# A change to a kernel

A Trainium2 kernel in raw Bass. Each change is traced through the code before it is run; then its result is given, and at the end why.

## The inputs

From the reference program:

~~~python
D_MODEL = 1024
BATCH = 1
SEQ = 512
DEPTH = 1
A_HEADS = 4
A_QK_DIM = 64
A_V_DIM = 128
A_WIDTH = A_HEADS * A_V_DIM
B_WIDTH = 512
B_CONV = 3
C_HEADDIM = 64
C_WIDTH = 512
C_HEADS = C_WIDTH // C_HEADDIM
C_GROUPS = 2
C_HPG = C_HEADS // C_GROUPS
C_STATE = 128
C_CONV = 4
C_CONV_CH = C_WIDTH + 2 * C_GROUPS * C_STATE
DT_MIN = 1e-3
DT_MAX = 1e-1
D_HEADS = 4
D_HEAD_DIM = 128
D_WIDTH = D_HEADS * D_HEAD_DIM
Q_BLOCK = 128
N_BRANCH = 4
BRANCH_WIDTH = 512
CHUNK = 64
D_FF = 2816
FFN_CONV = 3
EPS = 1e-6
NEG = -1e30
SPLITS = (A_HEADS * A_QK_DIM, A_HEADS * A_QK_DIM, A_WIDTH, A_WIDTH, A_HEADS, A_HEADS,
          B_WIDTH, B_WIDTH, B_WIDTH,
          C_WIDTH, C_CONV_CH, C_HEADS,
          D_WIDTH, D_WIDTH, D_WIDTH,
          N_BRANCH * D_MODEL)
P_IN = sum(SPLITS)
SPLIT_POINTS = tuple(int(v) for v in np.cumsum(SPLITS)[:-1])
kernel_name = 'hybrid_gated_mlstm_shortconv_ssd_stickbreak'
_drawn_inputs = setup_inputs
def setup_inputs(seed: int = 0) -> dict:
    key = jax.random.key(seed)
    ks = jax.random.split(key, 22)
    f32 = jnp.float32
    def nrm(k, shape, scale):
        return jax.random.normal(k, shape, f32) * scale
    def gain(k, shape):
        return 1.0 + 0.1 * jax.random.normal(k, shape, f32)
    dt0 = jnp.exp(jax.random.uniform(ks[9], (DEPTH, C_HEADS), f32, math.log(DT_MIN), math.log(DT_MAX)))
    return {
        'x': nrm(ks[0], (BATCH, SEQ, D_MODEL), 1.0),
        'mix_norm_g': gain(ks[1], (DEPTH, D_MODEL)),
        'w_in': nrm(ks[2], (DEPTH, D_MODEL, P_IN), D_MODEL ** -0.5),
        'a_igate_b': nrm(ks[3], (DEPTH, A_HEADS), 0.1),
        'a_fgate_b': jnp.linspace(3.0, 6.0, A_HEADS, dtype=f32)[None, :] + nrm(ks[4], (DEPTH, A_HEADS), 0.1),
        'a_norm_g': gain(ks[5], (DEPTH, A_WIDTH)),
        'b_conv_w': nrm(ks[6], (DEPTH, B_CONV, B_WIDTH), B_CONV ** -0.5),
        'c_conv_w': nrm(ks[7], (DEPTH, C_CONV, C_CONV_CH), C_CONV ** -0.5),
        'c_conv_b': nrm(ks[8], (DEPTH, C_CONV_CH), 0.02),
        'c_dt_bias': jnp.log(jnp.expm1(dt0)),
        'c_a_log': jnp.log(jax.random.uniform(ks[10], (DEPTH, C_HEADS), f32, 1.0, 16.0)),
        'c_d_skip': gain(ks[11], (DEPTH, C_HEADS)),
        'c_norm_g': gain(ks[12], (DEPTH, C_WIDTH)),
        'w_lift': nrm(ks[13], (DEPTH, N_BRANCH, BRANCH_WIDTH, D_MODEL), BRANCH_WIDTH ** -0.5),
        'w_out': nrm(ks[14], (DEPTH, D_MODEL, D_MODEL), D_MODEL ** -0.5),
        'ffn_norm_g': gain(ks[15], (DEPTH, D_MODEL)),
        'w_up': nrm(ks[16], (DEPTH, D_MODEL, 2 * D_FF), D_MODEL ** -0.5),
        'ffn_conv_w': nrm(ks[17], (DEPTH, FFN_CONV, 2 * D_FF), FFN_CONV ** -0.5),
        'ffn_conv_b': nrm(ks[18], (DEPTH, 2 * D_FF), 0.02),
        'w_down': nrm(ks[19], (DEPTH, D_FF, D_MODEL), D_FF ** -0.5),
        'final_norm_g': gain(ks[20], (D_MODEL,)),
    }
def setup_inputs(seed=0):
    import zlib
    import numpy as np
    out = dict(_drawn_inputs(seed))
    spreads = {}
    factors = {'a_igate_b': 8.0, 'c_conv_b': 5.022, 'ffn_conv_b': 4.88}
    for name, (base, spread) in spreads.items():
        noise = np.random.default_rng([zlib.crc32(name.encode()), seed]).standard_normal(out[name].shape)
        drawn = base * np.exp(spread * noise) if base else spread * noise
        out[name] = jnp.asarray(drawn.astype(out[name].dtype))
    for name, factor in factors.items():
        out[name] = (out[name] * factor).astype(out[name].dtype)
    return out
~~~

## The kernel

This version passes the check below. Parts that the changes do not touch are left out, as marked.

~~~python
from contextlib import ExitStack
import numpy as np
import concourse.bass as bass
from concourse import mybir
ALU = mybir.AluOpType
ACT = mybir.ActivationFunctionType
F32 = mybir.dt.float32
F32R = mybir.dt.float32r
P = 128
T = 512
D = 1024
KD = D // P
FF = 2816
NFF = FF // P
NB = T // P
BLK_W = [T - P * j for j in range(NB)]
BLK_O = [sum(BLK_W[:j]) for j in range(NB)]
PACK = sum(BLK_W)
EPS = 1e-6
NEG = -1e30
LINE = 512
NCOL = 4
A_HEADS, C_HEADS, D_HEADS = 4, 8, 4
A_SCALE = 64 ** -0.5
D_SCALE = 128 ** -0.5
U_DQ, U_DK, U_DV = 0, 4, 8
U_SMALL = 12
U_AQ, U_AK, U_AV, U_AO = 13, 15, 17, 21
U_XBC, U_GL_D, U_Z, U_B = 25, 33, 45, 49
U_GL_A, U_GL_B, U_GL_C = 61, 73, 85
U_OUT = 97
U_UP = U_OUT + KD
U_DOWN = U_UP + 2 * NFF
N_STREAM = U_DOWN
DOWN_K = [6, 6, 5, 5]
DOWN_K0 = [0, 6, 12, 17]
N_UNITS = U_DOWN + 4 * KD
RING = 4
GL = {U_GL_D: 0, U_GL_A: 1, U_GL_B: 0, U_GL_C: 1}
D_AT = [12 + 4 * h for h in range(D_HEADS)]
A_AT = [33 + 4 * h for h in range(A_HEADS)]
C_T = 52
C_AT = [C_T + 2 + 5 * (h // 2) + 2 * (h % 2) for h in range(C_HEADS)]
C_Y = [C_AT[2 * p + 1] + 2 for p in range(4)]
C_SQ = C_Y[3] + 2
V_MIX, V_FFN, V_FIN, V_AG = 0, 8, 16, 24
V_BCW, V_CCW, V_CCB, V_CNG, V_DSK = 28, 40, 72, 80, 84
V_FCW = 88
N_VEC = V_FCW + 4 * 2 * NFF
def front_tiles():
    made = {}
# ... lines 52 to 64 left out
def build(nc, w_stream, w_down, xT, vecs, rowsm, outT):
# ... lines 66 to 74 left out
    PEEL = 4
# ... lines 76 to 82 left out
    UPS = 2 * NFF - PEEL
    DOWN_READ = DVE0 + UPS
    DOWN_BANK = [(TILES0 + BANK0 + q) % 4 for q in range(2)]
    TH = T // 2
    def toks(e):
        return slice(e * TH, e * TH + TH)
    def gb(o):
        return GB[bank_of[o]]
    ctx = ExitStack()
    base = 16512
    def at(name, shape, dt, offset):
        return nc.alloc_sbuf_tensor_at(name, shape, dt, offset=offset)
    class Map:
        def __init__(self, offset):
            self.at = offset
        def put(self, name, shape, dt=F32):
            size = 4 * int(np.prod(shape[1:]))
            t = at(name, shape, dt, self.at)
            self.at += (size + 31) // 32 * 32
            return t
# ... lines 103 to 122 left out
    m.at = base + (m.at - base + LINE - 1) // LINE * LINE
# ... lines 124 to 128 left out
    m.at = G0 + 3 * 4 * 4 * T
    t0 = m.put("t0", [P, PACK])
# ... lines 131 to 133 left out
    ak = m.put("ak", [P, 2, T])
    av = m.put("av", [P, NB, T])
    ao = m.put("ao", [P, 4, T])
    C0 = m.at
# ... lines 138 to 141 left out
    enb = m.put("enb", [P, T])
    m.at += 4 * T
    Y1 = m.at
    y_hi1 = m.put("y_hi1", [P, 4, T], F32R)
    y_lo1 = m.put("y_lo1", [P, 4, T], F32R)
    assert m.at <= 229344, m.at
    y_hi, y_lo = (y_hi0, y_hi1), (y_lo0, y_lo1)
    g = Map(G0)
    dq, dk, dv = (g.put(n, [P, 4, T]) for n in ("dq", "dk", "dv"))
    x_in = at("x_in", [P, KD, T], F32, C0 + 4 * 4 * T)
    aq = at("aq", [P, A_HEADS, T], F32, C0)
    g = Map(Y1)
    negm = g.put("negm", [P, T])
    g_sp = g.put("g_sp", [40, T])
    g_ab = g.put("g_ab", [40, T])
    g_x = g.put("g_x", [40, T])
    g_row = g.put("g_row", [P, T])
    g_nm = g.put("g_nm", [4, 2, T])
    g_i = g.put("g_i", [4, T])
    g = Map(C0 + 4 * 4 * T)
    a_run = g.put("a_run", [40, PACK])
    g_one = g.put("g_one", [40, T])
    g_b = g.put("g_b", [40, T])
    sp_hi = g.put("sp_hi", [P, PACK], F32R)
    g_in = g.put("g_in", [P, T])
    assert g.at <= C0 + 12 * 4 * T
# ... lines 168 to 180 left out
    H_LO = g.at
# ... lines 182 to 187 left out
    GB = [ctx.enter_context(nc.psum_tensor(f"gb{i}", [P, T], F32)) for i in range(4)]
    X = [ctx.enter_context(nc.psum_tensor(f"xb{i}", [P, T], F32)) for i in range(4)]
    O_LAST, O_SUM = (GB[DOWN_BANK[1]], X[1]), (X[0], X[2])
    scr = nc.dram_tensor("scr_rows", [8, T], F32).ap()
    scr_x = nc.dram_tensor("scr_x", [P, KD, T], F32).ap()
    scr_a = nc.dram_tensor("scr_a", [8, PACK], F32).ap()
    names = """raw0 raw1 raw2 raw3 x0 x1 x2 x3 x4 x5 x6 x7 vec_loaded rsm_loaded built filled masks masks_r
        hi_ready lo_ready unit_done psum_read_dve psum_read_act act_own dve_own
        xg_hi xg_ready n1_sqr n1_acc n1_sum n1_rstd n1_xn n1_hi xn_ready
        merged_put merged_hi merged_ready
        d_scores d_masked d_soft_in d_soft d_sp_hi d_sp_lo d_suffix d_expo d_weights d_out d_hi d_lo
        g_sel g_sum g_split g_log g_rows g_en g_trans g_cols rows_out a_out
        a_nm a_en a_arg a_dec a_scores a_w a_wsum a_numden a_h a_sq a_sum a_rstd a_y a_hi a_lo
        b_hi b_lo x_tap z_made
        c_trans c_xdt c_cb c_cbm c_abc c_arg c_dec c_w c_y c_z c_sq c_acc c_sum c_rstd c_fin c_hi c_lo
        x_again x1_out x1_back wo_hi wo_xg_ready wo_sq wo_acc n2_sum n2_rstd
        f_tap f_tap1 f_conv f_silu f_h f_hi f_lo o_sq o_gain o_acc o_last o_sum o_rstd o_fin o_fin_pool
        out_stored""".split()
    S = {n: ctx.enter_context(nc.semaphore(n)) for n in names}
    block = ctx.enter_context(nc.Block())
    FIN_POOL = (2, 5, 7)
    FIN_DVE = (0, 1, 3, 4, 6)
    def gain(v, k):
        return vec[:, v + k:v + k + 1]
    def mg(k):
        return (y_hi0[:, k, :], y_lo0[:, k, :]) if k < 4 else (xn_hi[:, k, :], xn_lo[:, k, :])
    def x1g(k):
        return (xn_hi[:, k, :], xn_lo[:, k, :]) if k < 4 else (y_hi1[:, k - 4, :], y_lo1[:, k - 4, :])
    def merged_at(s):
        return {U_GL_C + 4: (0, 1), U_GL_C + 7: (2, 3), U_OUT - 1: (4, 5), U_OUT: (6, 7)}.get(s, ())
    def blk(j):
        return slice(BLK_O[j], BLK_O[j] + BLK_W[j])
    def diag(j):
        return slice(BLK_O[j], BLK_O[j] + P)
    @block.sync
    def _(sp):
        for k in range(KD):
            sp.dma_start(x_in[:, k, :], xT[:, k, :]).then_inc(S[f"x{k}"], 16)
            for r in {0: (0, 1), KD - 1: (2, 3)}.get(k, ()):
                sp.dma_start(raw[:, r, :], w_stream[r]).then_inc(S[f"raw{r}"], 16)
        with sp.Fori(1, U_DOWN // RING) as i:
            for r in range(RING):
# ... lines 230 to 248 left out
    def _(pool):
# ... lines 250 to 269 left out
        pool.affine_select(out=ident[:], in_=ident[:], compare_op=ALU.not_equal, fill=1.0, base=0,
                           pattern=[[-1, P]], channel_multiplier=1).then_inc(S["masks"], 1)
        pool.affine_select(out=tri[:], in_=tri[:], compare_op=ALU.is_ge, fill=0.0, base=0,
                           pattern=[[-1, P]], channel_multiplier=1).then_inc(S["masks"], 1)
        pool.affine_select(out=causal[:], in_=causal[:], compare_op=ALU.is_ge, fill=0.0, base=0,
                           pattern=[[1, P]], channel_multiplier=-1).then_inc(S["masks"], 1)
        pool.wait_ge(S["unit_done"], U_DV)
        pool.memset(negm[:], 0.0).then_inc(S["filled"], 1)
        pool.memset(g_x[:], 0.0).then_inc(S["masks"], 1)
        pool.memset(g_row[:], 0.0).then_inc(S["masks"], 1)
        for h in range(A_HEADS):
            z0 = 64 * (1 - h % 2)
            pool.wait_ge(S["masks"], 5 + h)
            pool.memset(aq[z0:z0 + 64, h, :], 0.0).then_inc(S["masks"], 1)
        pool.wait_ge(S["masks"], 9)
        pool.wait_ge(S["filled"], 4)
        pool.affine_select(out=negm[:], in_=negm[:], compare_op=ALU.is_ge, fill=NEG, base=-1,
                           pattern=[[1, T]], channel_multiplier=-1).then_inc(S["masks"], 1)
        pool.wait_ge(S["unit_done"], U_SMALL + 1)
        pool.memset(g_one[:], 1.0).then_inc(S["masks"], 1)
        pool.wait_ge(S["g_rows"], 1)
        pool.wait_ge(S["g_en"], 1)
        pool.dma_start(scr.rearrange("(w h) t -> h w t", h=4), g_nm[:, :, :]).then_inc(S["rows_out"], 16)
        pool.dma_start(scr_a, a_run[32:40, :]).then_inc(S["a_out"], 16)
        pool.wait_ge(S["rows_out"], 16)
        pool.wait_ge(S["a_out"], 16)
        for h in range(A_HEADS):
            if h:
                pool.wait_ge(S["a_arg"], 4 * h)
            pool.dma_start(nmb[:], scr[h:h + 1, :].to_broadcast([P, T])).then_inc(S["a_nm"], 16)
            if h:
                pool.wait_ge(S["a_h"], h)
            pool.dma_start(enb[:], scr[4 + h:5 + h, :].to_broadcast([P, T])).then_inc(S["a_en"], 16)
        for h in range(C_HEADS):
            if h:
                pool.wait_ge(S["c_arg"], 4 * h)
            else:
                pool.wait_ge(S["a_y"], 2 * A_HEADS)
            pool.dma_start(abc[:], scr_a[h:h + 1, :].to_broadcast([P, PACK])).then_inc(S["c_abc"], 16)
        pool.wait_ge(S["c_lo"], 4)
        pool.dma_start(x1[:], xT).then_inc(S["x_again"], 16)
# ... lines 311 to 321 left out
    def _(pe):
        def gemm(out, r, c0, rhs, ks, kk0=0, kstep=1, first=True, last_=True):
            for n, k in enumerate(ks):
                lo, hi = c0 + n * P, c0 + n * P + P
                for q, (w, x) in enumerate(((w_hi, 0), (w_hi, 1), (w_lo, 0))):
                    ins = pe.matmul(out, w[:, r, lo:hi], rhs(k)[x], start=(first and n == 0 and q == 0),
                                    stop=(last_ and n == len(ks) - 1 and q == 2))
            return ins
        def xn(k):
            return xn_hi[:, k, :], xn_lo[:, k, :]
        def xg(k):
            return y_hi[k // 4][:, k % 4, :], y_lo[k // 4][:, k % 4, :]
        def bank_free(o):
            before = [p for p in range(o) if bank_of[p] == bank_of[o]]
            if before:
                who, n = order[before[-1]]
                pe.wait_ge(S[f"psum_read_{who}"], n)
# ... lines 339 to 361 left out
                def yk(k):
                    return y_hi[s][:, k, :], y_lo[s][:, k, :]
# ... lines 364 to 386 left out
        for u in range(U_OUT):
# ... lines 388 to 395 left out
            if u == 2:
                pe.wait_ge(S["n1_acc"], KD)
                pe.wait_ge(S["built"], 3)
                pe.matmul(X[0][:, :], ones[:], stg[:, 0, :], start=True, stop=True).then_inc(S["n1_sum"], 1)
            if u == U_SMALL + 1:
                pe.wait_ge(S["g_sel"], 1)
                pe.wait_ge(S["psum_read_dve"], order[first_tile[U_SMALL]][1])
                pe.matmul(GB[3][0:96, :], sel[:], g_in[:], start=True, stop=True).then_inc(S["g_sum"], 1)
            if u == 22:
                pe.wait_ge(S["g_rows"], 1)
                pe.wait_ge(S["d_lo"], 2)
                for j in range(NB):
                    ins = pe.transpose(GB[3][:, j * P:j * P + P], g_row[:, j * P:j * P + P], ident[:])
                ins.then_inc(S["g_trans"], 1)
            if u in D_AT:
                h = D_AT.index(u)
                if h == 0:
                    pe.wait_ge(S["masks"], 10)
                    pe.wait_ge(S["psum_read_dve"], order[first_tile[U_DV] - 1][1])
                else:
                    pe.wait_ge(S["d_expo"], h)
                for j in range(NB):
                    ins = pe.matmul(X[j][:, 0:BLK_W[j]], dk[:, h, j * P:j * P + P], dq[:, h, j * P:T],
                                    start=True, stop=True)
                    ins.then_inc(S["d_scores"], 1)
            if u - 4 in D_AT:
                h = D_AT.index(u - 4)
                if h:
                    pe.wait_ge(S["d_lo"], h)
                else:
                    pe.wait_ge(S["g_split"], 1)
                    pe.wait_ge(S["psum_read_dve"], order[first_tile[U_SMALL] - 1][1])
# ... lines 428 to 434 left out
            if u - 3 in D_AT:
                h = D_AT.index(u - 3)
                if h == 0:
                    pe.wait_ge(S["masks_r"], 2)
                pe.wait_ge(S["d_sp_lo"], h + 1)
                for j in range(NB):
                    for jj in range(j, NB):
                        for part in (sp_hi, sp_lo):
                            ins = pe.matmul(X[j][:, P * (jj - j):BLK_W[j]], (tri_r if jj == j else ones_r)[:],
                                            part[:, blk(jj)], start=(jj == j and part is sp_hi),
                                            stop=(jj == NB - 1 and part is sp_lo), skip_group_check=True)
                    ins.then_inc(S["d_suffix"], 1)
            if u in A_AT:
                h = A_AT.index(u)
                if h == 0:
                    pe.wait_ge(S["d_expo"], 4)
                    pe.wait_ge(S["psum_read_dve"], order[first_tile[U_AO] - 1][1])
                else:
                    pe.wait_ge(S["a_h"], h)
                for j in range(NB):
                    ins = pe.matmul(X[j][:, 0:BLK_W[j]], ak[:, h // 2, j * P:j * P + P],
                                    aq[:, h, j * P:T], start=True, stop=True)
                    ins.then_inc(S["a_scores"], 1)
            if u - 2 in A_AT:
                h = A_AT.index(u - 2)
                pe.wait_ge(S["a_w"], h + 1)
                for j in range(NB):
                    pe.matmul(X[0][:, j * P:T], av[:, j, h * P:h * P + P], t0[:, blk(j)], start=(j == 0),
                              stop=(j == NB - 1), skip_group_check=True)
                pe.wait_ge(S["a_wsum"], h + 1)
                ins = pe.matmul(X[1][:, :], ones[:], stg[:, 0, :], start=True, stop=True)
                ins.then_inc(S["a_numden"], 1)
            if u - 4 in A_AT:
                h = A_AT.index(u - 4)
                pe.wait_ge(S["a_sq"], h + 1)
                if h == 0:
                    pe.wait_ge(S["d_lo"], 4)
                else:
                    pe.wait_ge(S["a_rstd"], h)
                pe.matmul(GB[3][:, :], ones[:], t1[:, T:2 * T], start=True, stop=True).then_inc(S["a_sum"], 1)
            if u == C_T:
                pe.wait_ge(S["z_made"], 8)
                pe.wait_ge(S["a_h"], 4)
                for b in range(NB):
                    for c in range(4):
# ... lines 480 to 502 left out
            if u == C_SQ + 2:
                pe.wait_ge(S["c_acc"], 1)
                pe.wait_ge(S["a_rstd"], 4)
                pe.matmul(GB[3][:, :], ones[:], t0[:, 0:T], start=True, stop=True).then_inc(S["c_sum"], 1)
        for u in range(U_OUT, U_UP):
            pe.wait_ge(S["lo_ready"], u + 1)
# ... lines 509 to 514 left out
        for u in range(U_UP, U_UP + PEEL):
            pe.wait_ge(S["lo_ready"], u + 1)
            bank_free(first_tile[u])
            for k in range(KD):
                if u == U_UP:
                    pe.wait_ge(S["wo_xg_ready"], k + 1)
                    if k == KD - 1:
                        pe.wait_ge(S["wo_acc"], KD)
                        pe.matmul(X[0][:, :], ones[:], f_ac[:], start=True, stop=True).then_inc(S["n2_sum"], 1)
                ins = gemm(gb(first_tile[u])[:, :], u % RING, k * P, x1g, [k], first=(k == 0), last_=(k == KD - 1))
            ins.then_inc(S["unit_done"], 1)
# ... lines 526 to 531 left out
        def hk(k):
            return h_hi[:, k, :], h_lo[:, k, :]
        def down(i, t):
            for q in range(4):
                pe.wait_ge(S["lo_ready"], U_DOWN + 8 * i + 4 * t + q + 1)
                if q == 0:
                    pe.wait_ge(S["psum_read_dve"], DOWN_READ - 1 + 2 * i + t)
                if t == 0:
                    pe.wait_ge(S["f_lo"], DOWN_K0[q] + DOWN_K[q])
                gemm(GB[DOWN_BANK[t]][:, :], (U_DOWN + q) % RING, 0, hk, range(DOWN_K0[q], DOWN_K0[q] + DOWN_K[q]),
                     first=(q == 0), last_=(q == 3)).then_inc(S["unit_done"], 1)
# ... lines 543 to 546 left out
        def last_sum(e):
            pe.wait_ge(S["o_acc"], KD - 1)
            pe.matmul(O_SUM[e][:, 0:TH], ones[:], f_ac[:, toks(e)], start=True, stop=False)
            pe.wait_ge(S["o_sq"], KD + e)
            pe.matmul(O_SUM[e][:, 0:TH], ones[:], f_sq[:, toks(e)], start=False, stop=True).then_inc(S["o_sum"], 1)
        for e in range(2):
            def hk_half(k):
                return h_hi[:, k, toks(e)], h_lo[:, k, toks(e)]
# ... lines 555 to 565 left out
    def _(act):
        own = [0]
        EXP_LN, SIGMOID, SILU = "natural_log_exp_and_others", "sigmoid_and_others", "silu_and_others"
        loaded = [None]
        def table(name):
            if loaded[0] != name:
                act.preload_act_table_set(name)
                loaded[0] = name
        def link(ins):
            own[0] = own[0] + 1
            ins.then_inc(S["act_own"], 1)
            act.wait_ge(S["act_own"], own[0])
        def hi(u, r, rep, n=1024):
            act.wait_ge(S[f"raw{r}"], 16 * rep + 16)
            act.activation(w_hi[:, r, 0:n], raw[:, r, 0:n], ACT.Copy).then_inc(S["hi_ready"], 1)
        def rstd(out, summed, n):
            table(EXP_LN)
            link(act.activation(out, summed, ACT.Ln, bias=cst[:, 1:2], scale=1.0 / n))
            return act.activation(out, out, ACT.Exp, scale=-0.5)
# ... lines 585 to 587 left out
        def square(k):
            if k >= 2:
                act.wait_ge(S["n1_acc"], k - 1)
            act.activation((nmb, enb)[k % 2][:], x_in[:, k, :], ACT.Square).then_inc(S["n1_sqr"], 1)
# ... lines 592 to 607 left out
        def evac(u):
            if made[u][0] == 0:
                return
            o = first_tile[u]
            ps = gb(o)
            if U_AO <= u < U_AO + 4:
                table(SIGMOID)
                act.activation(ao[:, u - U_AO, :], ps[:, :], ACT.Sigmoid).then_inc(S["psum_read_act"], 1)
            elif U_Z <= u < U_Z + 4:
                if u == U_Z:
                    act.wait_ge(S["a_scores"], NB * A_HEADS)
                table(SILU)
                act.activation(zy[:, u - U_Z, :], ps[:, :], ACT.Silu).then_inc(S["psum_read_act"], 1)
            elif U_XBC <= u < U_XBC + 8:
                c = u - U_XBC
                if c == 0:
                    act.wait_ge(S["a_out"], 16)
                    act.wait_ge(S["psum_read_dve"], order[first_tile[U_DV]][1])
                if c >= 2:
                    act.wait_ge(S["z_made"], c - 1)
                table(SILU)
                act.activation(stg[:, c % 2, :], ps[:, :], ACT.Identity, bias=vec[:, V_CCB + c:V_CCB + c + 1],
                               scale=vec[:, V_CCW + 4 * c + 3:V_CCW + 4 * c + 4]).then_inc(S["x_tap"], 1)
                for b in (c - 1, c) if c == 7 else (c - 1,) if c else ():
# ... lines 632 to 635 left out
            for g in GL:
                if g <= u < g + 12 and (u - g) % 3 < 2:
                    n = list(GL).index(g) * 4 + (u - g) // 3
                    if n == 0:
                        act.wait_ge(S["d_lo"], 4)
                    q = (u - g) % 3
                    table(SIGMOID)
                    if 1 <= n < 5:
                        act.wait_ge(S["psum_read_dve"], order[first_tile[U_GL_D + 3 * (n - 1) + 2] + q][1])
                    elif n >= 5:
                        act.wait_ge(S["merged_put"], 2 * (n - 5) + q + 1)
                    act.activation(gate[:, q, :], ps[:, :], ACT.Sigmoid).then_inc(S["psum_read_act"], 1)
        for u in range(U_OUT):
            act.wait_ge(S["unit_done"], u + 1)
            hi(u + RING, u % RING, (u + RING) // RING)
            s = u + 1
            if s - 4 in D_AT:
                h = D_AT.index(s - 4)
                table(EXP_LN)
                act.wait_ge(S["d_expo"], h + 1)
                act.activation(t1[:], t0[:], ACT.Exp).then_inc(S["d_weights"], 1)
            evac(u)
            if 2 <= u < 2 + KD // 2:
# ... lines 659 to 662 left out
            if s == 9:
                act.wait_ge(S["masks"], 3)
                act.activation(tri_r[:], tri[:], ACT.Copy).then_inc(S["masks_r"], 1)
                act.activation(ones_r[:], ones[:], ACT.Copy).then_inc(S["masks_r"], 1)
            if s - 5 in D_AT:
                h = D_AT.index(s - 5)
                act.wait_ge(S["d_out"], h + 1)
                act.activation(y_hi[0][:, h, :], GB[3][:, :], ACT.Copy).then_inc(S["d_hi"], 1)
            if s - 1 in D_AT:
                h = D_AT.index(s - 1)
# ... lines 673 to 679 left out
            if s - 2 in D_AT:
                h = D_AT.index(s - 2)
                act.wait_ge(S["d_soft"], h + 1)
                act.activation(sp_hi[:], t1[:], ACT.Copy).then_inc(S["d_sp_hi"], 1)
            if s == 15:
                table(EXP_LN)
                act.wait_ge(S["g_split"], 1)
                link(act.activation(g_ab[:], g_x[:], ACT.Abs))
                link(act.activation(g_ab[:], g_ab[:], ACT.Exp, scale=-1.0))
                act.activation(g_ab[:], g_ab[:], ACT.Ln, bias=cst[0:40, 0:1]).then_inc(S["g_log"], 1)
                act.activation(rsm[32:40, 3:4], rsm[32:40, 2:3], ACT.Exp).then_inc(S["g_log"], 1)
            if s == 20:
                table(EXP_LN)
                act.wait_ge(S["g_rows"], 1)
                act.activation(g_nm[:, 1, :], g_nm[:, 1, :], ACT.Exp).then_inc(S["g_en"], 1)
            if s in A_AT:
                h = A_AT.index(s)
                table(EXP_LN)
                act.wait_ge(S["a_arg"], 4 * (h + 1))
                act.activation(t0[:], t0[:], ACT.Exp).then_inc(S["a_dec"], 1)
            if s - 4 in A_AT:
                h = A_AT.index(s - 4)
                act.wait_ge(S["a_h"], h + 1)
                act.activation(t1[:, T:2 * T], t1[:, 0:T], ACT.Square).then_inc(S["a_sq"], 1)
            if s - 5 in A_AT:
                h = A_AT.index(s - 5)
                table(EXP_LN)
                act.wait_ge(S["a_sum"], h + 1)
                link(act.activation(t1[:, T:2 * T], GB[3][:, :], ACT.Ln,
                                    bias=cst[:, 1:2], scale=1.0 / P))
                act.activation(t1[:, T:2 * T], t1[:, T:2 * T], ACT.Exp, scale=-0.5).then_inc(S["a_rstd"], 1)
            if s - 6 in A_AT:
                h = A_AT.index(s - 6)
                act.wait_ge(S["a_y"], 2 * h + 2)
                act.activation(y_hi[1][:, h, :], t1[:, 0:T], ACT.Copy).then_inc(S["a_hi"], 1)
            if U_B <= s - 1 < U_B + 12 and (s - 1 - U_B) % 3 == 2:
                c = (s - 1 - U_B) // 3
                act.wait_ge(S["psum_read_dve"], order[first_tile[U_B + 3 * c + 2]][1])
                if c == 0:
                    act.wait_ge(S["unit_done"], U_GL_D + 12)
                act.activation(y_hi[0][:, c, :], stg[:, 1, :], ACT.Copy).then_inc(S["b_hi"], 1)
            if s in C_AT:
                h = C_AT.index(s)
# ... lines 723 to 733 left out
            if s == C_SQ + 3:
                act.wait_ge(S["c_sum"], 1)
                rstd(t1[:, 0:T], GB[3][:, :], T).then_inc(S["c_rstd"], 1)
            if s == C_SQ + 5:
                act.wait_ge(S["unit_done"], U_GL_A + 12)
                for c in range(4):
                    act.wait_ge(S["c_fin"], 5 + c)
                    act.activation(y_hi[1][:, c, :], zy[:, c, :], ACT.Copy).then_inc(S["c_hi"], 1)
            for k in merged_at(s):
                act.wait_ge(S["merged_put"], 2 * KD + k + 1)
                act.activation(mg(k)[0], merged[:, k, :], ACT.Copy).then_inc(S["merged_hi"], 1)
        for k in range(KD):
            u = U_OUT + k
# ... lines 747 to 753 left out
        for q in range(PEEL):
# ... lines 755 to 769 left out
            if side == 1:
                act.wait_ge(S["f_conv"], q)
                act.activation(f_si[:], f_cv[:, half, 0, :], ACT.Silu).then_inc(S["f_silu"], 1)
                act.wait_ge(S["f_h"], half + 1)
                act.activation(h_hi[:, half, :], f_cv[:, half, 1, :], ACT.Copy).then_inc(S["f_hi"], 1)
        def hi_loop(u, r, i, n=1024):
            act.wait_ge(S["unit_done"], u + 1)
            hi(0, r, i, n)
        with act.Fori(0, UPS // 4) as i:
            for q in range(4):
# ... lines 780 to 785 left out
                if side == 1:
                    act.wait_ge(S["f_conv"], tile)
                    act.activation(f_si[:], f_cv[:, half, 0, :], ACT.Silu).then_inc(S["f_silu"], 1)
                    act.wait_ge(S["f_h"], pair + 1)
                    act.activation(h_hi[:, pair, :], f_cv[:, half, 1, :], ACT.Copy).then_inc(S["f_hi"], 1)
        def down(i, t):
            for q in range(4):
                hi_loop(U_DOWN + 8 * i + 4 * t + q, (U_DOWN + q) % RING,
                        (U_DOWN + q + RING) // RING + 2 * i + t, DOWN_K[q] * P)
            act.wait_ge(S["psum_read_dve"], DOWN_READ + 2 * i + t + 1)
            act.activation(f_sq[:], x2[:, 2 * i + t, :], ACT.Square).then_inc(S["o_sq"], 1)
            act.activation(x2[:, 2 * i + t, :], x2[:, 2 * i + t, :], ACT.Identity,
                           scale=fin_g[:, 2 * i + t, :]).then_inc(S["o_gain"], 1)
            act.wait_ge(S["o_acc"], 2 * i + t + 1)
# ... lines 800 to 812 left out
    def _(dve):
        own = [0]
        def link(ins):
            own[0] = own[0] + 1
            ins.then_inc(S["dve_own"], 1)
            dve.wait_ge(S["dve_own"], own[0])
        def lo(u, r, n=1024):
            dve.wait_ge(S["hi_ready"], u + 1)
            dve.tensor_tensor(w_lo[:, r, 0:n], raw[:, r, 0:n], w_hi[:, r, 0:n].bitcast(F32), ALU.subtract)\
                .then_inc(S["lo_ready"], 1)
        def small_gain(u, r):
            dve.wait_ge(S["hi_ready"], u + 1)
            dve.tensor_tensor(w_small[:], raw[:, r, :].rearrange("p (k c) -> p k c", k=KD)[:, :, 0:P // NCOL],
                              vec[:, V_MIX:V_MIX + KD].unsqueeze(2).to_broadcast([P, KD, P // NCOL]), ALU.mult)\
                .then_inc(S["lo_ready"], 1)
        def split_lo(out, x, high):
            return dve.tensor_tensor(out, x, high.bitcast(F32), ALU.subtract)
        def split_gain(out, x, v, k, high):
            return dve.scalar_tensor_tensor(out=out, in0=x, scalar=gain(v, k), in1=high.bitcast(F32),
                                            op0=ALU.mult, op1=ALU.subtract)
# ... lines 833 to 842 left out
        def evac(u):
# ... lines 844 to 847 left out
            ps = gb(o)
            def read(ins):
                ins.then_inc(S["psum_read_dve"], 1)
            if u < U_DK:
                if u == 0:
                    dve.wait_ge(S["n1_rstd"], 1)
                read(dve.scalar_tensor_tensor(out=dq[:, u, :], in0=ps[:, :], scalar=D_SCALE, in1=stg[:, 1, :],
                                              op0=ALU.mult, op1=ALU.mult))
            elif u < U_DV:
                read(dve.tensor_tensor(dk[:, u - U_DK, :], ps[:, :], stg[:, 1, :], ALU.mult))
            elif u < U_DV + 4 or U_AV <= u < U_AV + 4:
                dst, c = (dv, (u - U_DV) // 2) if u < U_DV + 4 else (av, (u - U_AV) // 2)
                for q in range(2):
                    read(dve.tensor_copy(dst[:, 2 * q:2 * q + 2, 256 * c:256 * c + 256],
                                         gb(o + q)[:, :].rearrange("p (b c) -> p b c", b=2)))
            elif u == U_SMALL:
                read(dve.tensor_copy(g_in[:], ps[:, :]))
            elif U_AQ <= u < U_AK:
                dve.wait_ge(S["masks"], 9)
                for q in range(2):
                    z0 = 64 * q
                    ins = dve.tensor_scalar(aq[z0:z0 + 64, 2 * (u - U_AQ) + q, :], ps[z0:z0 + 64, :], A_SCALE,
                                            None, ALU.mult)
                read(ins)
            elif U_AK <= u < U_AV:
                read(dve.tensor_copy(ak[:, u - U_AK, :], ps[:, :]))
            elif U_XBC <= u < U_XBC + 8:
                c = u - U_XBC
                w = stg[:, c % 2, :]
                dve.wait_ge(S["x_tap"], c + 1)
                for back in (1, 2, 3):
                    tap = V_CCW + 4 * c + 3 - back
                    ins = dve.scalar_tensor_tensor(out=w[:, back:T], in0=ps[:, 0:T - back],
                                                   scalar=vec[:, tap:tap + 1], in1=w[:, back:T],
                                                   op0=ALU.mult, op1=ALU.add)
# ... lines 883 to 885 left out
            elif U_B <= u < U_B + 12:
                c, what = (u - U_B) // 3, (u - U_B) % 3
                if what == 0:
                    if c == 0:
                        dve.wait_ge(S["a_numden"], 4)
                    read(dve.tensor_copy(stg[:, 0, :], ps[:, :]))
                elif what == 1:
# ... lines 893 to 906 left out
            for g in GL:
                if g <= u < g + 12 and (u - g) % 3 == 2:
                    b = list(GL).index(g)
                    t = (u - g) // 3
                    for q in range(2):
# ... lines 912 to 918 left out
                        else:
                            dve.tensor_tensor(gt, ps[:, :], gt, ALU.mult).then_inc(S["psum_read_dve"], 1)
                            dve.wait_ge(S["psum_read_dve"], order[o + q][1])
                            if b >= 2:
# ... lines 923 to 925 left out
        for u in range(U_OUT):
# ... lines 927 to 933 left out
            if s - 4 in D_AT:
                h = D_AT.index(s - 4)
                for j in range(NB):
                    dve.wait_ge(S["d_suffix"], NB * h + j + 1)
                    ins = dve.tensor_tensor(t0[:, blk(j)], t0[:, blk(j)], X[j][:, 0:BLK_W[j]], ALU.subtract)
                ins.then_inc(S["d_expo"], 1)
            evac(u)
            if 2 <= u < 2 + KD // 2:
                for k in (2 * u - 4, 2 * u - 3):
                    dve.wait_ge(S["n1_hi"], k + 1)
                    split_gain(xn_lo[:, k, :], x_in[:, k, :], V_MIX, k, xn_hi[:, k, :]).then_inc(S["xn_ready"], 1)
            if s - 1 in D_AT:
                h = D_AT.index(s - 1)
                if h == 0:
                    dve.wait_ge(S["masks"], 10)
                if h:
                    dve.wait_ge(S["d_weights"], h)
                for j in range(NB):
                    dve.wait_ge(S["d_scores"], NB * h + j + 1)
                    ins = dve.tensor_tensor(t0[:, blk(j)], X[j][:, 0:BLK_W[j]], negm[:, 0:BLK_W[j]], ALU.add)
                ins.then_inc(S["d_masked"], 1)
            if s - 2 in D_AT:
                h = D_AT.index(s - 2)
                dve.wait_ge(S["d_soft_in"], h + 1)
                dve.scalar_tensor_tensor(out=t1[:], in0=t0[:], scalar=0.0, in1=t1[:], op0=ALU.max,
                                         op1=ALU.add).then_inc(S["d_soft"], 1)
                dve.wait_ge(S["d_sp_hi"], h + 1)
                split_lo(sp_lo[:], t1[:], sp_hi[:]).then_inc(S["d_sp_lo"], 1)
            if s - 5 in D_AT:
                h = D_AT.index(s - 5)
                dve.wait_ge(S["d_hi"], h + 1)
                split_lo(y_lo[0][:, h, :], GB[3][:, :], y_hi[0][:, h, :]).then_inc(S["d_lo"], 1)
            if s == 9:
                dve.wait_ge(S["masks"], 3)
                link(dve.memset(sel[:], 0.0))
                rows = ident[:].rearrange("p (c r) -> p r c", c=NCOL)
# ... lines 970 to 974 left out
            if s == 14:
                dve.wait_ge(S["masks"], 5)
                dve.wait_ge(S["rsm_loaded"], 16)
                dve.wait_ge(S["g_sum"], 1)
                ps = GB[3]
                link(dve.tensor_scalar(g_i[:], ps[0:4, :], rsm[0:4, 0:1], None, ALU.add))
                link(dve.tensor_scalar(g_x[0:4, :], ps[32:36, :], rsm[0:4, 1:2], -1.0, ALU.add, ALU.mult))
                dve.tensor_scalar(g_x[32:40, :], ps[64:72, :], rsm[32:40, 1:2], None, ALU.add)\
                    .then_inc(S["g_split"], 1)
            if s == 15:
                dve.wait_ge(S["g_log"], 2)
                dve.wait_ge(S["masks"], 11)
                link(dve.scalar_tensor_tensor(out=g_sp[:], in0=g_x[:], scalar=0.0, in1=g_ab[:], op0=ALU.max,
                                              op1=ALU.add))
                link(dve.tensor_tensor_scan(g_b[0:4, :], g_one[0:4, :], g_sp[0:4, :], 0.0, ALU.mult, ALU.add))
            if s == 17:
                link(dve.tensor_tensor(g_row[0:4, :], g_i[:], g_b[0:4, :], ALU.add))
                link(dve.tensor_tensor_scan(g_i[:], g_row[0:4, :], g_row[0:4, :], 0.0, ALU.max, ALU.max))
                link(dve.tensor_scalar(g_b[32:40, :], g_sp[32:40, :], rsm[32:40, 3:4], -1.0, ALU.mult, ALU.mult))
                link(dve.tensor_scalar(g_nm[:, 0, :], g_i[:], -1.0, None, ALU.mult))
                link(dve.tensor_tensor(g_nm[:, 1, :], g_b[0:4, :], g_i[:], ALU.subtract))
                link(dve.tensor_copy(g_row[32:40, :], g_sp[32:40, :]))
# ... lines 997 to 1010 left out
            if s in A_AT:
                h = A_AT.index(s)
                dve.wait_ge(S["a_nm"], 16 * (h + 1))
                if h:
                    dve.wait_ge(S["a_numden"], h)
                else:
                    dve.wait_ge(S["d_weights"], 4)
                for j in range(NB):
                    dve.tensor_scalar(t0[:, blk(j)], nmb[:, j * P:T], colT[:, j, h:h + 1], 0.0, ALU.add,
                                      ALU.min).then_inc(S["a_arg"], 1)
            if s - 1 in A_AT:
                h = A_AT.index(s - 1)
                dve.wait_ge(S["a_dec"], h + 1)
                if h == 0:
                    dve.wait_ge(S["z_made"], 8)
                for j in range(NB):
                    dve.wait_ge(S["a_scores"], NB * h + j + 1)
                    ins = dve.tensor_tensor(t0[:, blk(j)], t0[:, blk(j)], X[j][:, 0:BLK_W[j]], ALU.mult)
                link(ins)
                for j in range(NB):
                    ins = dve.tensor_tensor(t0[:, diag(j)], t0[:, diag(j)], causal[:], ALU.mult)
                ins.then_inc(S["a_w"], 1)
                dve.wait_ge(S["a_w"], h + 1)
                link(dve.tensor_copy(stg[:, 0, 0:P], t0[:, 0:P]))
                link(dve.tensor_tensor(stg[:, 0, P:T], t0[:, P:T], t0[:, blk(1)], ALU.add))
                link(dve.tensor_tensor(stg[:, 0, 2 * P:T], stg[:, 0, 2 * P:T], t0[:, blk(2)], ALU.add))
                dve.tensor_tensor(stg[:, 0, 3 * P:T], stg[:, 0, 3 * P:T], t0[:, blk(3)], ALU.add)\
                    .then_inc(S["a_wsum"], 1)
            if s - 3 in A_AT:
                h = A_AT.index(s - 3)
                dve.wait_ge(S["a_numden"], h + 1)
                dve.wait_ge(S["a_en"], 16 * (h + 1))
                if h:
                    dve.wait_ge(S["a_lo"], h)
                else:
                    dve.wait_ge(S["d_out"], 4)
# ... lines 1047 to 1049 left out
                link(dve.reciprocal(t1[:, T:2 * T], t1[:, T:2 * T]))
                dve.tensor_tensor(t1[:, 0:T], X[0][:, :], t1[:, T:2 * T], ALU.mult).then_inc(S["a_h"], 1)
            if s - 5 in A_AT:
                h = A_AT.index(s - 5)
                dve.wait_ge(S["a_rstd"], h + 1)
                dve.wait_ge(S["psum_read_act"], order[first_tile[U_AO + 3]][1])
                dve.scalar_tensor_tensor(out=t1[:, 0:T], in0=t1[:, 0:T], scalar=vec[:, V_AG + h:V_AG + h + 1],
                                         in1=t1[:, T:2 * T], op0=ALU.mult, op1=ALU.mult).then_inc(S["a_y"], 1)
                dve.wait_ge(S["a_y"], 2 * h + 1)
                dve.tensor_tensor(t1[:, 0:T], t1[:, 0:T], ao[:, h, :], ALU.mult).then_inc(S["a_y"], 1)
            if s - 6 in A_AT:
                h = A_AT.index(s - 6)
                dve.wait_ge(S["a_hi"], h + 1)
                split_lo(y_lo[1][:, h, :], t1[:, 0:T], y_hi[1][:, h, :]).then_inc(S["a_lo"], 1)
            if U_B <= s - 1 < U_B + 12 and (s - 1 - U_B) % 3 == 2:
                c = (s - 1 - U_B) // 3
                dve.wait_ge(S["b_hi"], c + 1)
                split_lo(y_lo[0][:, c, :], stg[:, 1, :], y_hi[0][:, c, :]).then_inc(S["b_lo"], 1)
            if s - 1 == C_T:
                dve.wait_ge(S["a_lo"], 4)
                for b in range(NB):
                    dve.wait_ge(S["c_trans"], b + 1)
# ... lines 1072 to 1111 left out
            if s == C_SQ + 1:
                dve.wait_ge(S["c_sq"], 4)
                link(dve.tensor_tensor(t0[:, 0:T], t0[:, 0:T], t0[:, T:2 * T], ALU.add))
                link(dve.tensor_tensor(t0[:, 0:T], t0[:, 0:T], t1[:, 0:T], ALU.add))
                dve.tensor_tensor(t0[:, 0:T], t0[:, 0:T], t1[:, T:2 * T], ALU.add).then_inc(S["c_acc"], 1)
            if s == C_SQ + 4:
                dve.wait_ge(S["c_rstd"], 1)
# ... lines 1119 to 1169 left out
        def up(i, q):
# ... lines 1171 to 1174 left out
            dve.wait_ge(S["f_conv"], tile)
            dve.tensor_tensor(f_sq[:], ps[:, :], f_rs[:], ALU.mult).then_inc(S["psum_read_dve"], 1)
            lo(U_UP + PEEL + RING + 4 * i + q, (U_UP + q) % RING)
            dve.wait_ge(S["f_tap"], tile + 1)
# ... lines 1179 to 1189 left out
        EARLY = (X1_FREE - PEEL // 2) // 2
# ... lines 1191 to 1199 left out
        def down(i, t):
            k = 2 * i + t
            for q in range(4):
                lo(U_DOWN + RING + 4 * k + q, (U_DOWN + q) % RING, DOWN_K[q] * P)
            dve.wait_ge(S["unit_done"], U_DOWN + 4 * k + 4)
            dve.tensor_tensor(x2[:, k, :], GB[DOWN_BANK[t]][:, :], x2[:, k, :], ALU.add)\
                .then_inc(S["psum_read_dve"], 1)
            dve.wait_ge(S["o_sq"], k + 1)
            dve.tensor_tensor(f_ac[:], f_ac[:], f_sq[:], ALU.add).then_inc(S["o_acc"], 1)
            dve.wait_ge(S["o_acc"], k + 1)
# ... lines 1210 to 1225 left out
    def slabs(w):
        k, n = w.shape
        return np.ascontiguousarray(w.reshape(k // P, P, n).transpose(1, 0, 2)).reshape(P, -1)
    c = np.cumsum([0, 256, 256, 512, 512, 4, 4, 512, 512, 512, 512, 1024, 8, 512, 512, 512, 4096])
    (aq, ak, av, ao, ai, af, bb, bc, bx, cz, cx, cdt, sq, sk, sv, gt) = [w_in[:, c[n]:c[n + 1]] for n in range(16)]
    stream = np.zeros((N_STREAM, P, 1024), np.float32)
    def put(u, w, width=P):
        for n in range(w.shape[1] // width):
            stream[u + n] = slabs(w[:, n * width:(n + 1) * width])
    def put_tokens(u, w):
        for n in range(2):
            s = slabs(w[:, 256 * n:256 * n + 256])
            stream[u + 2 * n], stream[u + 2 * n + 1] = s[:, :1024], s[:, 1024:]
# ... lines 1239 to 1265 left out
    def cols(v):
        v = v.reshape(-1, v.shape[-1] // P, P)
        return v.transpose(2, 1, 0)
# ... lines 1269 to 1282 left out
    rows = np.zeros((40, 4), np.float32)
# ... lines 1284 to 1289 left out
def kernel(**inputs):
    import concourse.bacc as bacc
    from concourse.bass_utils import run_bass_kernel_spmd
    nc = bacc.Bacc("TRN2", target_bir_lowering=False, num_devices=1)
    arrays = lay_out(inputs)
    aps = [nc.dram_tensor(n, a.shape, mybir.dt.from_np(a.dtype), kind="ExternalInput").ap()
           for n, a in arrays.items()]
    out = nc.dram_tensor("outT", (P, KD, T), F32, kind="ExternalOutput").ap()
    build(nc, *aps, out)
    r = run_bass_kernel_spmd(nc, [arrays], core_ids=[0])
    got = r.results[0]["outT"]
    return np.ascontiguousarray(got.transpose(2, 1, 0)).reshape(1, T, D)
~~~

## The check

Each version is built for the chip and then run in the instruction-level simulator with its race detector on. The run must end, and the outputs must be finite and agree with the reference within bounds. A version can fail by a data race, a semaphore race, a deadlock, NaN or inf, wrong values, a read of memory that it has not written, or a refusal by the build. The simulator fills memory that was never written with NaN and refuses most reads of bytes that still belong to an earlier tile. The race detector takes semaphore waits and drains, with what follows from them, as order. Queue order serves between TensorE's matmuls and transposes, except in the row-tile case below; on another engine it does not order a compute instruction's write after an earlier compute instruction's read, whatever the distance. It also counts as data races, when nothing orders them, two engines on one PSUM bank and 32-partition quadrant, reads included; two matmuls from different row tiles of one tiling mode into one bank and quadrant; and two Pool instructions in which different Q7 cores both read or both write the same 16 partitions, the cores being counted from each operand's start partition. A wait on an engine's compute instruction covers its earlier compute instructions. Most reads of SBUF or PSUM bytes last written under another tensor's name are refused, padding included.

## Change 1, to the kernel above

~~~diff
--- before.py
+++ after.py
@@ -39,6 +39,7 @@
 GL = {U_GL_D: 0, U_GL_A: 1, U_GL_B: 0, U_GL_C: 1}
 D_AT = [12 + 4 * h for h in range(D_HEADS)]
 A_AT = [33 + 4 * h for h in range(A_HEADS)]
+A_PAIR = [A_AT[0], A_AT[2] - 1]
 C_T = 52
 C_AT = [C_T + 2 + 5 * (h // 2) + 2 * (h % 2) for h in range(C_HEADS)]
 C_Y = [C_AT[2 * p + 1] + 2 for p in range(4)]
@@ -149,7 +150,10 @@
     g = Map(G0)
     dq, dk, dv = (g.put(n, [P, 4, T]) for n in ("dq", "dk", "dv"))
     x_in = at("x_in", [P, KD, T], F32, C0 + 4 * 4 * T)
-    aq = at("aq", [P, A_HEADS, T], F32, C0)
+    aq = at("aq", [P, A_HEADS // 2, T], F32, C0)
+    sc_0 = at("sc_0", [P, 2 * T], F32, C0 + 2 * 4 * T)
+    sc_1 = at("sc_1", [P, T], F32, C0 + 16 * 4 * T)
+    assert C0 + 17 * 4 * T <= Y1
     g = Map(Y1)
     negm = g.put("negm", [P, T])
     g_sp = g.put("g_sp", [40, T])
@@ -197,7 +201,7 @@
         merged_put merged_hi merged_ready
         d_scores d_masked d_soft_in d_soft d_sp_hi d_sp_lo d_suffix d_expo d_weights d_out d_hi d_lo
         g_sel g_sum g_split g_log g_rows g_en g_trans g_cols rows_out a_out
-        a_nm a_en a_arg a_dec a_scores a_w a_wsum a_numden a_h a_sq a_sum a_rstd a_y a_hi a_lo
+        a_nm a_en a_arg a_dec a_scores a_kept a_w a_wsum a_numden a_h a_sq a_sum a_rstd a_y a_hi a_lo
         b_hi b_lo x_tap z_made
         c_trans c_xdt c_cb c_cbm c_abc c_arg c_dec c_w c_y c_z c_sq c_acc c_sum c_rstd c_fin c_hi c_lo
         x_again x1_out x1_back wo_hi wo_xg_ready wo_sq wo_acc n2_sum n2_rstd
@@ -217,6 +221,11 @@
         return {U_GL_C + 4: (0, 1), U_GL_C + 7: (2, 3), U_OUT - 1: (4, 5), U_OUT: (6, 7)}.get(s, ())
     def blk(j):
         return slice(BLK_O[j], BLK_O[j] + BLK_W[j])
+    def odd_scores(j):
+        return (GB[3][:, :], X[3][:, P:T], X[2][:, 2 * P:T], X[1][:, 3 * P:T])[j]
+    def odd_kept(j):
+        return sc_0[:, 0:T] if j == 0 else sc_0[:, T:T + BLK_W[1]] if j == 1 else \
+            sc_1[:, BLK_O[j] - BLK_O[2]:BLK_O[j] - BLK_O[2] + BLK_W[j]]
     def diag(j):
         return slice(BLK_O[j], BLK_O[j] + P)
     @block.sync
@@ -277,11 +286,7 @@
         pool.memset(negm[:], 0.0).then_inc(S["filled"], 1)
         pool.memset(g_x[:], 0.0).then_inc(S["masks"], 1)
         pool.memset(g_row[:], 0.0).then_inc(S["masks"], 1)
-        for h in range(A_HEADS):
-            z0 = 64 * (1 - h % 2)
-            pool.wait_ge(S["masks"], 5 + h)
-            pool.memset(aq[z0:z0 + 64, h, :], 0.0).then_inc(S["masks"], 1)
-        pool.wait_ge(S["masks"], 9)
+        pool.wait_ge(S["masks"], 5)
         pool.wait_ge(S["filled"], 4)
         pool.affine_select(out=negm[:], in_=negm[:], compare_op=ALU.is_ge, fill=NEG, base=-1,
                            pattern=[[1, T]], channel_multiplier=-1).then_inc(S["masks"], 1)
@@ -410,7 +415,7 @@
             if u in D_AT:
                 h = D_AT.index(u)
                 if h == 0:
-                    pe.wait_ge(S["masks"], 10)
+                    pe.wait_ge(S["masks"], 6)
                     pe.wait_ge(S["psum_read_dve"], order[first_tile[U_DV] - 1][1])
                 else:
                     pe.wait_ge(S["d_expo"], h)
@@ -444,20 +449,26 @@
                                             part[:, blk(jj)], start=(jj == j and part is sp_hi),
                                             stop=(jj == NB - 1 and part is sp_lo), skip_group_check=True)
                     ins.then_inc(S["d_suffix"], 1)
-            if u in A_AT:
-                h = A_AT.index(u)
-                if h == 0:
+            if u in A_PAIR:
+                g = A_PAIR.index(u)
+                if g == 0:
                     pe.wait_ge(S["d_expo"], 4)
+                    pe.wait_ge(S["d_lo"], 4)
                     pe.wait_ge(S["psum_read_dve"], order[first_tile[U_AO] - 1][1])
                 else:
-                    pe.wait_ge(S["a_h"], h)
-                for j in range(NB):
-                    ins = pe.matmul(X[j][:, 0:BLK_W[j]], ak[:, h // 2, j * P:j * P + P],
-                                    aq[:, h, j * P:T], start=True, stop=True)
-                    ins.then_inc(S["a_scores"], 1)
+                    pe.wait_ge(S["a_h"], 2)
+                    pe.wait_ge(S["a_rstd"], 1)
+                for q, j in ((0, 0), (1, 0), (0, 1), (1, 1), (0, 2), (1, 3), (1, 2), (0, 3)):
+                    rows = slice(64 * q, 64 * q + 64)
+                    out = X[j][:, 0:BLK_W[j]] if q == 0 else odd_scores(j)
+                    ins = pe.matmul(out, ak[rows, g, j * P:j * P + P], aq[rows, g, j * P:T], start=True, stop=True,
+                                    skip_group_check=True)
+                ins.then_inc(S["a_scores"], 1)
             if u - 2 in A_AT:
                 h = A_AT.index(u - 2)
                 pe.wait_ge(S["a_w"], h + 1)
+                if h % 2 == 0:
+                    pe.wait_ge(S["a_kept"], NB * (h // 2 + 1))
                 for j in range(NB):
                     pe.matmul(X[0][:, j * P:T], av[:, j, h * P:h * P + P], t0[:, blk(j)], start=(j == 0),
                               stop=(j == NB - 1), skip_group_check=True)
@@ -615,7 +626,8 @@
                 act.activation(ao[:, u - U_AO, :], ps[:, :], ACT.Sigmoid).then_inc(S["psum_read_act"], 1)
             elif U_Z <= u < U_Z + 4:
                 if u == U_Z:
-                    act.wait_ge(S["a_scores"], NB * A_HEADS)
+                    act.wait_ge(S["a_scores"], 2)
+                    act.wait_ge(S["a_w"], A_HEADS)
                 table(SILU)
                 act.activation(zy[:, u - U_Z, :], ps[:, :], ACT.Silu).then_inc(S["psum_read_act"], 1)
             elif U_XBC <= u < U_XBC + 8:
@@ -692,6 +704,13 @@
                 table(EXP_LN)
                 act.wait_ge(S["g_rows"], 1)
                 act.activation(g_nm[:, 1, :], g_nm[:, 1, :], ACT.Exp).then_inc(S["g_en"], 1)
+            if u in A_PAIR:
+                g = A_PAIR.index(u)
+                act.wait_ge(S["a_scores"], g + 1)
+                if g == 1:
+                    act.wait_ge(S["a_w"], 2)
+                for j in range(NB):
+                    act.activation(odd_kept(j), odd_scores(j), ACT.Copy).then_inc(S["a_kept"], 1)
             if s in A_AT:
                 h = A_AT.index(s)
                 table(EXP_LN)
@@ -863,12 +882,7 @@
             elif u == U_SMALL:
                 read(dve.tensor_copy(g_in[:], ps[:, :]))
             elif U_AQ <= u < U_AK:
-                dve.wait_ge(S["masks"], 9)
-                for q in range(2):
-                    z0 = 64 * q
-                    ins = dve.tensor_scalar(aq[z0:z0 + 64, 2 * (u - U_AQ) + q, :], ps[z0:z0 + 64, :], A_SCALE,
-                                            None, ALU.mult)
-                read(ins)
+                read(dve.tensor_scalar(aq[:, u - U_AQ, :], ps[:, :], A_SCALE, None, ALU.mult))
             elif U_AK <= u < U_AV:
                 read(dve.tensor_copy(ak[:, u - U_AK, :], ps[:, :]))
             elif U_XBC <= u < U_XBC + 8:
@@ -945,7 +959,7 @@
             if s - 1 in D_AT:
                 h = D_AT.index(s - 1)
                 if h == 0:
-                    dve.wait_ge(S["masks"], 10)
+                    dve.wait_ge(S["masks"], 6)
                 if h:
                     dve.wait_ge(S["d_weights"], h)
                 for j in range(NB):
@@ -983,7 +997,7 @@
                     .then_inc(S["g_split"], 1)
             if s == 15:
                 dve.wait_ge(S["g_log"], 2)
-                dve.wait_ge(S["masks"], 11)
+                dve.wait_ge(S["masks"], 7)
                 link(dve.scalar_tensor_tensor(out=g_sp[:], in0=g_x[:], scalar=0.0, in1=g_ab[:], op0=ALU.max,
                                               op1=ALU.add))
                 link(dve.tensor_tensor_scan(g_b[0:4, :], g_one[0:4, :], g_sp[0:4, :], 0.0, ALU.mult, ALU.add))
@@ -1023,9 +1037,15 @@
                 dve.wait_ge(S["a_dec"], h + 1)
                 if h == 0:
                     dve.wait_ge(S["z_made"], 8)
-                for j in range(NB):
-                    dve.wait_ge(S["a_scores"], NB * h + j + 1)
-                    ins = dve.tensor_tensor(t0[:, blk(j)], t0[:, blk(j)], X[j][:, 0:BLK_W[j]], ALU.mult)
+                dve.wait_ge(S["a_scores"], h // 2 + 1)
+                if h % 2:
+                    dve.wait_ge(S["a_kept"], NB * (h // 2 + 1))
+                    dve.tensor_tensor(t0[:, 0:BLK_O[2]], t0[:, 0:BLK_O[2]], sc_0[:, 0:BLK_O[2]], ALU.mult)
+                    ins = dve.tensor_tensor(t0[:, BLK_O[2]:PACK], t0[:, BLK_O[2]:PACK],
+                                            sc_1[:, 0:PACK - BLK_O[2]], ALU.mult)
+                else:
+                    for j in range(NB):
+                        ins = dve.tensor_tensor(t0[:, blk(j)], t0[:, blk(j)], X[j][:, 0:BLK_W[j]], ALU.mult)
                 link(ins)
                 for j in range(NB):
                     ins = dve.tensor_tensor(t0[:, diag(j)], t0[:, diag(j)], causal[:], ALU.mult)
~~~

### Trace

1. The hunks in order.
 - `A_PAIR = [33, 40]`.
 - `aq` shrinks to [P, 2, T]; `sc_0` lies at C0+4096 and `sc_1` at C0+32768.
 - Semaphore `a_kept` is new.
 - `odd_scores` and `odd_kept` map the odd head's blocks to GB[3], X[3], X[2], X[1] and to SBUF.
 - The pool memsets of `aq` go, and the `masks` counts fall by four (10 to 6, 11 to 7).
 - PE scores run per pair, with 64-row operands, into X and GB[3].
 - PE numerators of even heads wait on `a_kept`.
 - The `zy` evacuation waits on `a_scores` 2 and `a_w` 4.
 - ScalarE copies the odd scores out at u in A_PAIR.
 - The `aq` evacuation becomes one instruction over all partitions.
 - VectorE multiplies even heads from X and odd heads from `sc_0`/`sc_1`.

2. Space. `aq` takes 2·512·4 = 4096 bytes, C0 to C0+4096. `sc_0` takes 4096, ending at C0+8192, where `x_in` starts. `sc_1` takes 2048, from C0+16·2048 to C0+17·2048, and an assert holds that end at or below Y1. The lines that place tensors between C0 and `enb` are left out, but `m.at += 4 * T` leaves a 2048-byte hole before Y1 that fits `sc_1`. With BLK_O = 0, 512, 896, 1152, `sc_0` holds 0:512 and 512:896, and `sc_1` holds 0:256 and 256:384. The DVE reads `sc_0[0:896]` and `sc_1[0:384]`, exactly what ScalarE writes. All in bounds and written first.

3. The `masks` counts. Three affine_selects, `g_x` and `g_row` give 5; `negm` gives 6; `g_one` gives 7. The readers at 6 and 7 match, and `masks` 3 and 5 elsewhere keep their meaning. Is any zero of `aq` still needed? The new matmuls take `aq[rows, g]` with 64 rows of one head, so no padding is read. `aq[:, u - U_AQ, :]` for u = 13, 14 fills both slots under the name `aq` before PE's `psum_read_dve` wait. Closed.

4. Deadlock around `a_w`. ScalarE's evac(45) waits for `a_w` 4. The DVE makes it at u = 45 from `a_dec` 4 (ScalarE u = 44), `a_scores` 2 (PE u = 40) and `a_kept` 8 (ScalarE u = 40). `hi` for u = 45 is issued before evac, so the printed DVE weight split has its input. In the DVE's u = 45 trip, the block needing `a_rstd` 3 stands after the `a_w` block. PE at u = 40 waits `a_h` 2 (DVE u = 39) and `a_rstd` 1 (ScalarE u = 37), both earlier. No cycle shows.

5. GB[3] in time. Pair 0 writes it at u = 33 after `d_lo` 4; ScalarE copies it; `a_sum` of head 0 writes at u = 37 after `a_sq` 1, which ScalarE issues at u = 36, later than the copies. Pair 1 writes at u = 40 after `a_rstd` 1, then `a_sum` of head 1 at u = 41 waits `a_sq` 2. In ScalarE's u = 40 trip the copies precede that square, so the wait covers them. GB[3] holds up.

6. The pair's matmuls, in issue order (q, j): (0,0) to X[0]; (1,0) to GB[3]; (0,1) to X[1] columns 0:384; (1,1) to X[3] 128:512; (0,2) to X[2] 0:256; (1,3) to X[1] 384:512; (1,2) to X[2] 256:512; (0,3) to X[3] 0:128. Columns are disjoint and each is a single `start=True` product, so bit clearing does no harm. Does the order protect the banks? q = 0 operands start at partition 0 and q = 1 at partition 64, with 64 rows each: two row tiles of one mode. The output spans all 128 partitions, so all four quadrants. X[1], X[2] and X[3] each receive one matmul of each row tile, and only the last instruction of the eight carries an increment; no wait stands among them. The Trainium skill's PSUM page states that different row tiles may not write one bank at once and that software must synchronise them, disjoint columns included. The check excepts row tiles from queue order. Two or three instructions of spacing are no wait. This is a race on X[1], X[2] and X[3], on every run of the pair.

7. Readers of those banks, head 0. PE's one increment puts `a_scores` at 1. ScalarE in trip u = 33 waits `a_scores` 1 and reads GB[3], X[3], X[2], X[1] in that order. The DVE at s = 34 (u = 33) waits `a_dec` 1, `z_made` 8 and `a_scores` 1, then for even h reads X[0], X[1], X[2], X[3]. Is either side held back by the other? `a_dec` 1 comes from ScalarE at s = 33, trip u = 32, before the copies, so it does not cover them. `a_kept` is waited on by the DVE only for odd h, and ScalarE waits on `a_w` only when g == 1. PE's `a_kept` wait is later and on PE. So ScalarE and VectorE read X[1], X[2] and X[3] unordered, in the same quadrants. The PSUM page counts reads against reads as a bank collision, and the check counts them too.

8. The same place for pair 1. ScalarE's copies run at u = 40. The DVE's head 2 multiply at u = 41 waits `a_dec` 3, issued by ScalarE at s = 41, which is the same trip u = 40 and lies after the copies in the code. That wait covers them, so the reader conflict belongs to pair 0 alone. The row-tile conflict of step 6 recurs in pair 1.

9. Overwrites of `sc_0`/`sc_1` and X. ScalarE waits `a_w` 2 before the second set of copies, after head 1's multiplies. PE at u = 35 waits `a_w` 1 and `a_kept` 4 before X[0] and X[1] are rewritten. At u = 40 `a_h` 2 covers the reads of head 1's sums. `zy` waits `a_w` 4 after head 3 reads `sc_0`. These places are sound, and values would be right if timing allowed.

10. Weighing. Space, mask counts, GB[3] reuse, buffer reuse and deadlock all close. Two faults stay open at u = 33: matmuls from row tiles 0 and 64 into X[1], X[2] and X[3] with no wait between, met first and independent of schedule; then ScalarE's copies beside VectorE's head 0 multiply on those banks. Both are PSUM bank conflicts that nothing orders. The forecast is a data race, reported at the first pair's scores.

Verdict before the run: it fails with a data race (chance of passing: 3 in 100).

### Result

The version failed with a data race.

~~~text
PsumBankConflict: PSUM bank conflict (core 0): PE WRITE(xb1) and the earlier PE WRITE(xb1) both use PSUM bank 5, partitions 0-31, and nothing orders them: the earlier instruction is PE instruction #1125 and engine PE is only synchronized with PE instructions through #1050. PSUM collision: two Tensor Engine matmuls from different row tiles (stationary operands at SBUF partitions 0 and 64, tiling mode 64x128) write the same PSUM bank quadrant (partitions 0-127 and 0-127) without ordering. The PE array runs different row tiles of one tiling mode concurrently; on trn2 this is NRT error 1004 (PSUM_COLLISION) at 4 or more fp32 columns per matmul and silently wrong sums at 1-2 columns.
Prior Instruction I-1612 :  PE Matmult out=[dt.float32@xb1_set:[[512, 128], [1, 384]]] in=[dt.float32@aq_87_set+128:[[1024, 64], [1, 384]], dt.float32@ak_73_set+128:[[1024, 64], [1, 128]]] start_tensor_calc=True stop_tensor_calc=True tile_size=(64, 128) tile_position=(0, 0) 
Current Instruction I-1615 :  PE Matmult out=[dt.float32@xb1_set+384:[[512, 128], [1, 128]]] in=[dt.float32@aq_87_set+65920:[[1024, 64], [1, 128]], dt.float32@ak_73_set+65920:[[1024, 64], [1, 128]]] start_tensor_calc=True stop_tensor_calc=True tile_size=(64, 128) tile_position=(64, 0) 
~~~

## Trying a fix

Step 6 found this: #1615, rows from partition 64, writes `xb1` columns 384:512 beside I-1612, rows from partition 0, in columns 0:384, with PE synchronized only through #1050. Banks need separating by head, or a wait where shared; step 7's readers need ordering too.

~~~diff
--- before.py
+++ after.py
@@ -202,5 +202,5 @@
         d_scores d_masked d_soft_in d_soft d_sp_hi d_sp_lo d_suffix d_expo d_weights d_out d_hi d_lo
         g_sel g_sum g_split g_log g_rows g_en g_trans g_cols rows_out a_out
-        a_nm a_en a_arg a_dec a_scores a_kept a_w a_wsum a_numden a_h a_sq a_sum a_rstd a_y a_hi a_lo
+        a_nm a_en a_arg a_dec a_tile a_scores a_kept a_w a_wsum a_numden a_h a_sq a_sum a_rstd a_y a_hi a_lo
         b_hi b_lo x_tap z_made
         c_trans c_xdt c_cb c_cbm c_abc c_arg c_dec c_w c_y c_z c_sq c_acc c_sum c_rstd c_fin c_hi c_lo
@@ -222,6 +222,8 @@
     def blk(j):
         return slice(BLK_O[j], BLK_O[j] + BLK_W[j])
+    def even_scores(j):
+        return (X[0][:, :], X[1][:, 0:3 * P], X[2][:, 0:2 * P], X[1][:, 3 * P:T])[j]
     def odd_scores(j):
-        return (GB[3][:, :], X[3][:, P:T], X[2][:, 2 * P:T], X[1][:, 3 * P:T])[j]
+        return (GB[3][:, :], X[3][:, P:T], X[2][:, 2 * P:T], X[3][:, 0:P])[j]
     def odd_kept(j):
         return sc_0[:, 0:T] if j == 0 else sc_0[:, T:T + BLK_W[1]] if j == 1 else \
@@ -459,9 +461,13 @@
                     pe.wait_ge(S["a_h"], 2)
                     pe.wait_ge(S["a_rstd"], 1)
-                for q, j in ((0, 0), (1, 0), (0, 1), (1, 1), (0, 2), (1, 3), (1, 2), (0, 3)):
+                for q, j in ((0, 2), (1, 0), (0, 0), (1, 1), (0, 1), (1, 3), (0, 3), (1, 2)):
+                    if (q, j) == (1, 2):
+                        pe.wait_ge(S["a_tile"], g + 1)
                     rows = slice(64 * q, 64 * q + 64)
-                    out = X[j][:, 0:BLK_W[j]] if q == 0 else odd_scores(j)
+                    out = even_scores(j) if q == 0 else odd_scores(j)
                     ins = pe.matmul(out, ak[rows, g, j * P:j * P + P], aq[rows, g, j * P:T], start=True, stop=True,
                                     skip_group_check=True)
+                    if (q, j) == (0, 2):
+                        ins.then_inc(S["a_tile"], 1)
                 ins.then_inc(S["a_scores"], 1)
             if u - 2 in A_AT:
@@ -1039,6 +1045,6 @@
                     dve.wait_ge(S["z_made"], 8)
                 dve.wait_ge(S["a_scores"], h // 2 + 1)
+                dve.wait_ge(S["a_kept"], NB * (h // 2 + 1))
                 if h % 2:
-                    dve.wait_ge(S["a_kept"], NB * (h // 2 + 1))
                     dve.tensor_tensor(t0[:, 0:BLK_O[2]], t0[:, 0:BLK_O[2]], sc_0[:, 0:BLK_O[2]], ALU.mult)
                     ins = dve.tensor_tensor(t0[:, BLK_O[2]:PACK], t0[:, BLK_O[2]:PACK],
@@ -1046,5 +1052,5 @@
                 else:
                     for j in range(NB):
-                        ins = dve.tensor_tensor(t0[:, blk(j)], t0[:, blk(j)], X[j][:, 0:BLK_W[j]], ALU.mult)
+                        ins = dve.tensor_tensor(t0[:, blk(j)], t0[:, blk(j)], even_scores(j), ALU.mult)
                 link(ins)
                 for j in range(NB):
~~~

X[1] now serves only even-head tiles, X[3] only odd ones; X[2] is shared, and its second write waits on the first through `a_tile`. VectorE waits on `a_kept` before every multiply, so ScalarE's copies precede its reads; those copies wait on nothing later, so no cycle appears. The remaining risk is that `sc_0` or `sc_1` meets a tensor placed in a left-out line, which the first fault would have hidden. Chance of passing: 82 in 100.

The patched version passed the check.

The pass confirms that, in the simulator, separating X[1] and X[3] by head and waiting on `a_tile` for X[2] cures the fault; the patched version was not run on a chip. No run tested the `a_kept` hunk alone. The patch gives up any overlap of VectorE's head 0 multiply with ScalarE's copies, and of (0, 2) with (1, 2). "#1615" should read I-1615, an instruction name. The printed lines show no other place to mend.

## Why change 1 failed

The deciding rule stands in the check's text and on the Trainium skill's PSUM page: different row tiles of one tiling mode need synchronising on one bank and quadrant. Before the change, each score matmul multiplied 128 rows of a zero-padded `aq`, a single row tile, so queue order served. A chip is harmed too: error 1004 at 4 or more columns per matmul, and the smallest of these has 128.

The trace in hindsight. Step 6 decided it, and named the reported pair of writes among its three banks.

One phrase there is false: "Two or three instructions of spacing". By position the pairs lie 3 apart on X[1] (third and sixth), 2 on X[2] (fifth and seventh) and 4 on X[3] (fourth and eighth).

Step 7's second fault, ScalarE's copies beside VectorE's head 0 multiply on X[1] to X[3], follows from the printed waits, but no run reported it. In the patched version those two share X[2] alone, and `dve.wait_ge(S["a_kept"], NB * (h // 2 + 1))` now stands before both branches.

Step 2's fit of `sc_1` and step 4's ordering rest partly on left-out lines. The patched version keeps both, so its pass supports them in the simulator.

To carry over. When matmuls use different row tiles of one tiling mode, such as the 64-row halves here, list for each PSUM bank and quadrant which row tiles write it, and look for a semaphore wait or a drain that orders them. Disjoint columns and issue order on the queue do not serve there.
